# A change to a kernel

A Trainium2 kernel in Tile. Each change is traced through the code before it is run; then its result is given, and at the end why.

## The inputs

From the reference program:

~~~python
D_MODEL = 2048
BATCH = 1
SEQ = 256
DEPTH = 4
N_MIXERS = 3
EPS = 1e-6
BLOCK = 128
NEG_INF = -1e30
N_BUCKETS = 32
MAX_DISTANCE = 128
N_BIAS_HEADS = 32
MEM_LEN = 256
MEM_HEADS = 4
MEM_HEAD_DIM = 256
MEM_WIDTH = MEM_HEADS * MEM_HEAD_DIM
SELF_WIDTH = D_MODEL
BRANCH_WIDTH = SELF_WIDTH + MEM_WIDTH
A_HEADS = 16
A_Q_LORA = 1536
A_KV_LORA = 512
A_NOPE = 128
A_ROPE = 64
A_V = 128
ROPE_THETA = 10000.0
A_IN = A_Q_LORA + A_KV_LORA + A_ROPE + MEM_WIDTH + BRANCH_WIDTH
B_HEADS = N_BIAS_HEADS
B_KV_HEADS = 4
B_HEAD_DIM = 64
IDX_HEADS = 16
IDX_DIM = 64
IDX_TOPK_MAX = 256
B_IN = (B_HEADS * B_HEAD_DIM + 2 * B_KV_HEADS * B_HEAD_DIM + IDX_HEADS * IDX_DIM
        + IDX_DIM + IDX_HEADS + MEM_WIDTH + BRANCH_WIDTH)
C_HEADS = N_BIAS_HEADS
C_KV_HEADS = 4
C_HEAD_DIM = 64
WINDOW = 128
C_IN = C_HEADS * C_HEAD_DIM + 2 * C_KV_HEADS * C_HEAD_DIM + MEM_WIDTH + BRANCH_WIDTH
N_A = (DEPTH + 2) // 3
N_B = (DEPTH + 1) // 3
N_C = DEPTH // 3
_drawn_inputs = setup_inputs
def setup_inputs(seed: int = 0) -> dict:
    key = jax.random.key(seed)
    ks = jax.random.split(key, 16)
    nrm = jax.random.normal
    f32 = jnp.float32
    return {
        "x": nrm(ks[0], (BATCH, SEQ, D_MODEL), f32),
        "mem": nrm(ks[1], (BATCH, MEM_LEN, D_MODEL), f32),
        "norm_in": 1.0 + 0.02 * nrm(ks[2], (DEPTH, D_MODEL), f32),
        "final_norm": 1.0 + 0.02 * nrm(ks[3], (D_MODEL,), f32),
        "mem_norm": 1.0 + 0.02 * nrm(ks[4], (D_MODEL,), f32),
        "rel_bias": 0.2 * nrm(ks[5], (N_BUCKETS, N_BIAS_HEADS), f32),
        "w_in_a": nrm(ks[6], (N_A, D_MODEL, A_IN), f32) * D_MODEL ** -0.5,
        "a_q_norm": 1.0 + 0.02 * nrm(ks[7], (N_A, A_Q_LORA), f32),
        "w_uq": nrm(ks[8], (N_A, A_Q_LORA, A_HEADS * (A_NOPE + A_ROPE)), f32) * A_Q_LORA ** -0.5,
        "a_kv_norm": 1.0 + 0.02 * nrm(ks[9], (N_A, A_KV_LORA), f32),
        "w_ukv": nrm(ks[10], (N_A, A_KV_LORA, A_HEADS * (A_NOPE + A_V)), f32) * A_KV_LORA ** -0.5,
        "w_in_b": nrm(ks[11], (N_B, D_MODEL, B_IN), f32) * D_MODEL ** -0.5,
        "w_in_c": nrm(ks[12], (N_C, D_MODEL, C_IN), f32) * D_MODEL ** -0.5,
        "c_sinks": nrm(ks[13], (N_C, C_HEADS), f32),
        "w_mem_kv": nrm(ks[14], (DEPTH, D_MODEL, 2 * MEM_WIDTH), f32) * D_MODEL ** -0.5,
        "w_out": nrm(ks[15], (DEPTH, BRANCH_WIDTH, D_MODEL), f32) * BRANCH_WIDTH ** -0.5,
    }
def setup_inputs(seed=0):
    import zlib
    import numpy as np
    out = dict(_drawn_inputs(seed))
    spreads = {}
    factors = {'norm_in': 3.601,
     'final_norm': 2.943,
     'mem_norm': 8.0,
     'a_q_norm': 8.0,
     'a_kv_norm': 8.0,
     'c_sinks': 5.247}
    for name, (base, spread) in spreads.items():
        noise = np.random.default_rng([zlib.crc32(name.encode()), seed]).standard_normal(out[name].shape)
        drawn = base * np.exp(spread * noise) if base else spread * noise
        out[name] = __import__('jax').numpy.asarray(drawn.astype(out[name].dtype))
    for name, factor in factors.items():
        out[name] = (out[name] * factor).astype(out[name].dtype)
    return out
~~~

## The kernel

This version passes the check below.

~~~python
import math
from contextlib import ExitStack
import concourse.bass as bass
import concourse.tile as tile
from concourse import mybir
from concourse._compat import with_exitstack
F32 = mybir.dt.float32
F32R = mybir.dt.float32r
I32 = mybir.dt.int32
AF = mybir.ActivationFunctionType
OP = mybir.AluOpType
AX = mybir.AxisListType
P = 128
S = 256
D = 2048
EPS = 1e-6
NEG = -1e30
TAKEN = -3e38
BIG = 3e38
A_QL, A_KVL, A_ROPE, A_NOPE = 1536, 512, 64, 128
MEMW = 1024
ST = 2
N_TAB = 384
PQ, AUX, WR = 5, 3, 5
@with_exitstack
def kernel_body(ctx: ExitStack, tc: tile.TileContext, a: dict, out: bass.AP,
                             kinds=(0, 1, 2, 0)):
    nc = tc.nc
    depth = len(kinds)
    cst = ctx.enter_context(tc.tile_pool(name="cst", bufs=1))
    wp = ctx.enter_context(tc.tile_pool(name="wp", bufs=1))
    act = ctx.enter_context(tc.tile_pool(name="act", bufs=1))
    wk = ctx.enter_context(tc.tile_pool(name="wk", bufs=1))
    ps = ctx.enter_context(tc.tile_pool(name="ps", bufs=1, space=bass.MemoryType.PSUM))
    dr = ctx.enter_context(tc.tile_pool(name="dr", bufs=1, space=bass.MemoryType.DRAM))
    def misc(name, dt=F32):
        return ps.tile([P, 512], dt, name=name, tag="mp", bufs=4)
    def tmp(name, n=512, dt=F32):
        return wk.tile([P, n], dt, name=name, tag=f"t{n}", bufs=3)
    def small(name, n, dt=F32, bufs=None):
        return wk.tile([P, n], dt, name=name, tag=f"s{n}" if bufs is None else name,
                       bufs=bufs or 6)
    def f32(ap):
        return ap.bitcast(F32)
    def part_tile(dt=F32R):
        return wk.tile([P, 512], dt, name="hl", tag="hl", bufs=3)
    def copy_act(o, i, scale=1.0):
        nc.scalar.activation(o, i, AF.Copy, scale=scale)
    def split(hi, lo, src):
        copy_act(hi, src)
        nc.vector.tensor_sub(lo, src, f32(hi))
    x = [cst.tile([P, D], F32, name=f"x{t}") for t in range(2)]
    xin = a["x"].rearrange("b (t p) d -> t p (b d)", p=P)
    min_ = a["mem"].rearrange("b (t p) d -> t p (b d)", p=P)
    gvec = cst.tile([P, P], F32, name="gvec")
    nc.scalar.dma_start(gvec, a["l_norms"])
    def features(src, c, eng):
        q = act.tile([P, 4, S], F32, name="ft", tag="pq", bufs=PQ)
        for k in range(0, 4, 2):
            eng.dma_start(q[:, k:k + 2, :], src[:, 4 * c + k:4 * c + k + 2, :])
        return q
    mft = [features(a["l_mem"], c, nc.scalar) for c in range(2)]
    ident = cst.tile([P, P], F32, name="ident")
    nc.scalar.dma_start(ident, a["c_ident"])
    warm = small("warm", 2)
    nc.vector.memset(warm, 0.0)
    nc.scalar.activation(warm, warm, AF.Exp)
    identr = cst.tile([P, P], F32R, name="identr")
    nc.vector.tensor_copy(identr, ident)
    ones = cst.tile([P, P], F32, name="ones")
    nc.vector.memset(ones, 1.0)
    caus = cst.tile([P, S], F32, name="caus")
    cos = cst.tile([P, 2, A_ROPE], F32, name="cos")
    sin = cst.tile([P, 2, A_ROPE], F32, name="sin")
    nsink = cst.tile([P, 32], F32, name="nsink")
    def late_constants():
        for c in range(2):
            for t in range(2):
                cs = slice(c * 1024, (c + 1) * 1024)
                tc.keep_in_program_order(nc.sync.dma_start(x[t][:, cs], xin[t][:, cs]))
        tc.keep_in_program_order(nc.gpsimd.dma_start(caus, a["c_caus"]))
        tc.keep_in_program_order(nc.gpsimd.dma_start(cos, a["c_cos"].rearrange("(t p) d -> p t d", p=P)))
        tc.keep_in_program_order(nc.gpsimd.dma_start(sin, a["c_sin"].rearrange("(t p) d -> p t d", p=P)))
        sk = a["c_sinks"]
        tc.keep_in_program_order(nc.gpsimd.dma_start(
            nsink, bass.AP(tensor=sk.tensor, offset=sk.offset, ap=[[0, P], [1, 32]])))
        nc.vector.tensor_scalar(nsink, nsink, -1.0, None, op0=OP.mult)
    flat = [dr.tile([32, N_TAB], F32, name=f"flat{v}") for v in range(2)]
    tabs = [[dr.tile([P, 8, N_TAB], F32, name=f"tab{v}{g}") for g in range(4)] for v in range(2)]
    def bias_table(v):
        oh = wk.tile([32, N_TAB], F32, name="oh", tag="t512", bufs=3)
        nc.gpsimd.dma_start(oh, a["c_onehot"])
        rb = wk.tile([32, 32], F32, name="rb", tag="rb", bufs=1)
        nc.gpsimd.dma_start(rb, a["rel_bias"])
        mk = wk.tile([32, N_TAB], F32, name=f"mk{v}", tag="t512", bufs=3)
        nc.gpsimd.dma_start(mk, a["c_tabmask"][v])
        pt = misc("pt")
        nc.tensor.matmul(pt[:32, :N_TAB], rb, oh, start=True, stop=True)
        tb = act.tile([P, 2, 4, S], F32, name=f"tb{v}", tag="y", bufs=2)[:32, 0, :2, :].rearrange(
            "p a b -> p (a b)")[:, :N_TAB]
        nc.vector.tensor_add(tb, pt[:32, :N_TAB], mk)
        nc.gpsimd.dma_start(flat[v], tb)
    def table_copies(v, g):
        src = bass.AP(tensor=flat[v].tensor, offset=flat[v].offset + g * 8 * N_TAB,
                      ap=[[0, P], [1, 8 * N_TAB]])
        tc.keep_in_program_order(nc.gpsimd.dma_start(tabs[v][g].rearrange("p h n -> p (h n)"), src))
    def rsqrt_mean(dst, ssq, n):
        m = ssq.shape[-1]
        v = small("rv", m)
        nc.vector.tensor_scalar(v, ssq, 1.0 / n, EPS, op0=OP.mult, op1=OP.add)
        i0 = small("ri", m, I32)
        nc.vector.tensor_scalar(i0, v.bitcast(I32), 1, None, op0=OP.arith_shift_right)
        i1 = small("rj", m, I32)
        nc.vector.tensor_scalar(i1, i0, -1.0, float(0x5F3759DF), op0=OP.mult, op1=OP.add)
        y = i1.bitcast(F32)
        for it in range(3):
            u = small("ru", m)
            nc.vector.scalar_tensor_tensor(u, y, -0.5, y, op0=OP.mult, op1=OP.mult)
            w = small("rw", m)
            nc.vector.tensor_mul(w, u, v)
            y2 = dst if it == 2 else small("ry", m)
            nc.vector.scalar_tensor_tensor(y2, w, 1.5, y, op0=OP.add, op1=OP.mult)
            y = y2
    def spread(dst, cols):
        pr = misc("spr")
        for t in range(2):
            dg = wk.tile([P, S], F32, name="dg", tag="z", bufs=3)[:, :P]
            nc.vector.tensor_scalar(dg, ident, cols[:, t:t + 1], None, op0=OP.mult)
            nc.tensor.matmul(pr[:, t * P:(t + 1) * P], ones, dg, start=True, stop=True)
        nc.vector.tensor_copy(dst, pr[:, :S])
    def to_features(dst, t, src, gcol, n=4):
        tp = misc("tp")
        for j in range(n):
            nc.tensor.transpose(tp[:, j * P:(j + 1) * P], src[:, j * P:(j + 1) * P], ident)
        xg = tmp("xg")
        nc.vector.tensor_mul(xg[:, :n * P].rearrange("p (j c) -> p j c", j=n),
                             tp[:, :n * P].rearrange("p (j c) -> p j c", j=n),
                             gvec[:, gcol:gcol + n][:, :, None].to_broadcast([P, n, P]))
        sl = slice(t * P, (t + 1) * P)
        g3 = xg[:, :n * P].rearrange("p (j c) -> p j c", j=n)
        split(dst[:, 0, :n, sl], dst[:, 1, :n, sl], g3)
    def weighted_parts(dst, src, gcol):
        for k in range(4):
            g = gvec[:, gcol + k:gcol + k + 1]
            copy_act(dst[:, 0, k, :], src[:, k, :], scale=g)
            nc.vector.scalar_tensor_tensor(dst[:, 1, k, :], src[:, k, :], g, f32(dst)[:, 0, k, :],
                                           op0=OP.mult, op1=OP.subtract)
    def square_sum(col, src):
        junk = tmp("junk")
        nc.scalar.activation(junk[:, :src.shape[-1]], src, AF.Square, accum_out=col)
    def stage(w, k0, m, cols):
        n = cols[1] if len(cols) == 2 else cols[1] * cols[4]
        wr = wp.tile([P, ST * 512], F32, name="wr", tag="wr", bufs=WR)
        src = w[k0 * P:(k0 + m) * P, :].rearrange("(k p) n -> p k n", p=P)
        dst = wr[:, :m * n].rearrange("p (k n) -> p k n", k=m)
        if len(cols) == 2:
            nc.sync.dma_start(dst, src[:, :, cols[0]:cols[0] + n])
        else:
            c0, r, step, off, width = cols
            for k in range(m):
                nc.sync.dma_start(dst[:, k, :].rearrange("p (r c) -> p r c", r=r),
                                  src[:, k, c0:c0 + r * step].rearrange("p (r c) -> p r c", r=r)
                                  [:, :, off:off + width])
        return wr, n
    def parts_of(wr, c0, n):
        wh = wp.tile([P, 512], F32R, name="wh", tag="wh", bufs=3)
        wl = wp.tile([P, 512], F32R, name="wl", tag="wl", bufs=3)
        split(wh[:, :n], wl[:, :n], wr[:, c0:c0 + n])
        return wh, wl
    def rows_by(xt, kts, w, k0, cols, name, prepare=None):
        acc = [ps.tile([P, 512], F32, name=f"acc_{name}{t}", tag="acc", bufs=4) for t in range(2)]
        for s in range(0, kts, ST):
            m = min(ST, kts - s)
            wr, n = stage(w, k0 + s, m, cols)
            if prepare is not None and s % 4 == 0:
                prepare(s // 4)
            for k in range(m):
                wh, wl = parts_of(wr, k * n, n)
                q = xt[(s + k) // 4]
                for t in range(2):
                    xh, xl = (q[:, v, (s + k) % 4, t * P:(t + 1) * P] for v in range(2))
                    first, last = s + k == 0, s + k == kts - 1
                    nc.tensor.matmul(acc[t][:, :n], xh, wh[:, :n], start=first, stop=False)
                    nc.tensor.matmul(acc[t][:, :n], xh, wl[:, :n], start=False, stop=False)
                    nc.tensor.matmul(acc[t][:, :n], xl, wh[:, :n], start=False, stop=last)
        return acc
    def columns_by(xt, kts, w, k0, cols, name):
        acc = [ps.tile([P, 2, S], F32, name=f"acc_{name}{j}", tag="acc", bufs=4) for j in range(2)]
        for s in range(0, kts, 2 * ST):
            m = min(2 * ST, kts - s)
            wr, n = stage(w, k0 + s, m, cols)
            for k2 in range(0, m, 2):
                wh, wl = parts_of(wr, k2 * S, 2 * S)
                for k in range(2):
                    kt = s + k2 + k
                    q = xt[kt // 4]
                    first, last = kt == 0, kt == kts - 1
                    for j in range(2):
                        o = k * S + j * P
                        nc.tensor.matmul(acc[j], wh[:, o:o + P], q[:, :, kt % 4, :],
                                         start=first, stop=False)
                        nc.tensor.matmul(acc[j][:, 0, :], wl[:, o:o + P], q[:, 0, kt % 4, :],
                                         start=False, stop=last)
        return acc
    def total(acc, name="z"):
        z = wk.tile([P, S], F32, name=name, tag="z", bufs=3)
        copy_act(z, acc[:, 1, :])
        nc.vector.tensor_add(z, z, acc[:, 0, :])
        return z
    def head_parts(dst, acc):
        for j in range(2):
            copy_act(dst[:, 0, j, :], acc[j][:, 0, :])
            z = wk.tile([P, S], F32, name="zl", tag="z", bufs=3)
            nc.vector.tensor_sub(z, acc[j][:, 0, :], f32(dst)[:, 0, j, :])
            nc.vector.tensor_add(dst[:, 1, j, :], z, acc[j][:, 1, :])
    class Norm:
        def __init__(self, layer):
            self.layer = layer
            self.ss = small("xss", 8, bufs=2)
            self.at = []
        def chunk(self, c):
            q = act.tile([P, 2, 4, S], F32R, name="xT", tag="xT", bufs=4)
            self.at.append(q)
            if self.layer == 0:
                weighted_parts(q, features(a["l_x"], c, nc.sync), 64 + c * 4)
            for t in range(2):
                src = x[t][:, c * 512:(c + 1) * 512]
                if self.layer:
                    to_features(q, t, src, 64 + self.layer * 16 + c * 4)
                square_sum(self.ss[:, t * 4 + c:t * 4 + c + 1], src)
        def finish(self):
            s2 = small("xs2", 2)
            nc.vector.tensor_reduce(s2, self.ss.rearrange("p (t c) -> p t c", t=2), AX.X, OP.add)
            self.rstd = small("xr", 2, bufs=3)
            rsqrt_mean(self.rstd, s2, D)
            self.eighth = small("x8", 2, bufs=3)
            nc.vector.tensor_scalar(self.eighth, self.rstd, 0.125, None, op0=OP.mult)
            half = small("xh", 2)
            nc.vector.tensor_scalar(half, self.rstd, 0.5, None, op0=OP.mult)
            self.half = wk.tile([P, S], F32, name="half", tag="half", bufs=1)
            spread(self.half, half)
        def col(self, which, t):
            return getattr(self, which)[:, t:t + 1]
    mkT = [[dr.tile([P, 2, 2, S], F32R, name=f"mkT{i}{h}") for h in range(4)] for i in range(depth)]
    mv = [[dr.tile([P, 2, 2, 512], F32R, name=f"mv{i}{p}") for p in range(2)] for i in range(depth)]
    def memory():
        mrstd = cst.tile([P, 2], F32, name="mrstd")
        m16 = cst.tile([P, 2], F32, name="m16")
        mbc = act.tile([P, S], F32, name="mbc", tag="kr", bufs=1)
        mss = small("mss", 8, bufs=2)
        mT = [act.tile([P, 2, 4, S], F32R, name="mT", tag=f"big{c}") for c in range(4)]
        def prepare(c):
            if c < 2:
                mft.append(features(a["l_mem"], c + 2, nc.scalar))
            weighted_parts(mT[c], mft[c], c * 4)
        def row_scales():
            for c in range(4):
                q = act.tile([P, 2, 512], F32, name="mrow", tag="pq", bufs=PQ)
                for t in range(2):
                    tc.keep_in_program_order(
                        nc.sync.dma_start(q[:, t, :], min_[t][:, c * 512:(c + 1) * 512]))
                    square_sum(mss[:, t * 4 + c:t * 4 + c + 1], q[:, t, :])
            s2 = small("ms2", 2)
            nc.vector.tensor_reduce(s2, mss.rearrange("p (t c) -> p t c", t=2), AX.X, OP.add)
            rsqrt_mean(mrstd, s2, D)
            nc.vector.tensor_scalar(m16, mrstd, 0.0625, None, op0=OP.mult)
            spread(mbc, m16)
        def values(i, p_, acc):
            v = [act.tile([P, 2, 512], F32R, name="mv", tag="aux", bufs=AUX) for z in range(2)]
            for t in range(2):
                sc = mrstd[:, t:t + 1]
                copy_act(v[0][:, t, :], acc[t], scale=sc)
                nc.vector.scalar_tensor_tensor(v[1][:, t, :], acc[t], sc, f32(v[0])[:, t, :],
                                               op0=OP.mult, op1=OP.subtract)
            for z in range(2):
                nc.gpsimd.dma_start(mv[i][p_][:, z], v[z])
        def keys(i, h, acc):
            kT = act.tile([P, 2, 2, S], F32R, name="mkT", tag="pq", bufs=PQ)
            for j in range(2):
                z = total(acc[j])
                zs = wk.tile([P, S], F32, name="zs", tag="z", bufs=3)
                nc.vector.tensor_mul(zs, z, mbc)
                split(kT[:, 0, j, :], kT[:, 1, j, :], zs)
            nc.gpsimd.dma_start(mkT[i][h], kT)
        copies = [(v, g) for v in range(2) for g in range(4)]
        for i in range(depth):
            w = a["w_mem_kv"][i]
            for p_ in range(2):
                begins = i == p_ == 0
                acc = rows_by(mT, 16, w, 0, (MEMW + p_ * 512, 512), "mv", prepare if begins else None)
                if not begins:
                    values(i, p_, acc)
                for h in (2 * p_, 2 * p_ + 1):
                    acck = columns_by(mT, 16, w, 0, (h * 256, 256), "mk")
                    if begins and h == 0:
                        row_scales()
                        values(i, p_, acc)
                    keys(i, h, acck)
                if begins:
                    late_constants()
                step = 2 * i + p_
                if step == 0:
                    for c in range(4):
                        nm.chunk(c)
                    nm.finish()
                    bias_table(0)
                    bias_table(1)
                for c in copies[:2 if step == 1 else 1]:
                    table_copies(*c)
                copies = copies[2 if step == 1 else 1:]
    def transposed(dst, srcs):
        for i0 in range(0, len(srcs), 4):
            i1 = min(len(srcs), i0 + 4)
            tp = misc("tr", F32R)
            for i in range(i0, i1):
                nc.tensor.transpose(tp[:, (i - i0) * P:(i - i0 + 1) * P], srcs[i], identr)
            copy_act(dst(i0, i1), f32(tp)[:, :(i1 - i0) * P].rearrange("p (j c) -> p j c", c=P))
    def gate(nm, w, c0):
        gT = act.tile([P, 4, S], F32, name="gT", tag="gT", bufs=2)
        for h in range(2):
            acc = columns_by(nm.at, 16, w, 0, (c0 + h * S, S), "g")
            for j in range(2):
                z = total(acc[j])
                hz = wk.tile([P, S], F32, name="hz", tag="z", bufs=3)
                nc.vector.tensor_mul(hz, z, nm.half)
                th = wk.tile([P, S], F32, name="th", tag="e", bufs=4)
                nc.scalar.activation(th, hz, AF.Tanh)
                nc.vector.scalar_tensor_tensor(gT[:, 2 * h + j, :], th, 1.0, hz, op0=OP.add, op1=OP.mult)
        return gT
    def gated(y, o, gT, j):
        yt = tmp("yt")
        nc.vector.tensor_mul(yt, o, gT[:, j:j + 2, :].rearrange("p a b -> p (a b)"))
        y3 = yt.rearrange("p (a b) -> p a b", a=2)
        split(y[:, 0, j:j + 2, :], y[:, 1, j:j + 2, :], y3)
    def normalized(e, r, n):
        copy_act(e[:, :n], e[:, :n], scale=r)
    def weights_T(es, blocks):
        tp = misc("ptp")
        for i, (b, k) in enumerate(blocks):
            nc.tensor.transpose(tp[:, i * P:(i + 1) * P], es[b][:, k * P:(k + 1) * P], ident)
        return tp
    def attend(o, v, pT):
        nc.tensor.matmul(o, v[0], pT[:, :S], start=True, stop=False)
        nc.tensor.matmul(o[:, P:], v[1], pT[:, S:S + P], start=False, stop=True)
    def masked_softmax(score, bias, scale=None, nsk=None):
        es = []
        mn, sm = small("mn", 2), small("sm", 2)
        for b in range(2):
            n = (b + 1) * P
            sp = score(b)
            u = wk.tile([P, S], F32, name="u", tag="e", bufs=4)
            bi = bias(b, n)
            if b == 0:
                nc.vector.tensor_add(u[:, :n], sp[:, n:2 * n], bi)
                bi = u[:, :n]
            nc.vector.tensor_tensor_reduce(u[:, :n], sp[:, :n], bi, -1.0,
                                           nsk if nsk is not None else BIG,
                                           op0=OP.add, op1=OP.min, accum_out=mn[:, b:b + 1])
            e = wk.tile([P, S], F32, name="e", tag="e", bufs=4)
            if scale is None:
                nc.scalar.activation(e[:, :n], u[:, :n], AF.Exp, bias=mn[:, b:b + 1], scale=-1.0,
                                     accum_out=sm[:, b:b + 1])
            else:
                ms = small("ms", 2)
                nc.vector.tensor_mul(ms[:, :1], mn[:, b:b + 1], scale[0][:, b:b + 1])
                nc.scalar.activation(e[:, :n], u[:, :n], AF.Exp, bias=ms[:, :1],
                                     scale=scale[1][:, b:b + 1], accum_out=sm[:, b:b + 1])
            es.append(e)
        r = small("rc", 2)
        if nsk is not None:
            d = small("sd", 2)
            nc.vector.tensor_scalar(d, mn, nsk, None, op0=OP.subtract)
            e2 = small("se", 2)
            nc.scalar.activation(e2, d, AF.Exp)
            s3 = small("sa", 2)
            nc.vector.tensor_add(s3, sm, e2)
            nc.vector.reciprocal(r, s3)
        else:
            nc.vector.reciprocal(r, sm)
        for b in range(2):
            normalized(es[b], r[:, b:b + 1], (b + 1) * P)
        return weights_T(es, [(0, 0), (1, 0), (1, 1)])
    def memory_project(nm, i, w, mq0, g0, part):
        kT, qT = [], []
        v = [act.tile([P, 2, 512], F32R, name="mvr", tag="aux", bufs=AUX) for z in range(2)]
        for z in range(2):
            nc.gpsimd.dma_start(v[z], mv[i][part][:, z])
        for h in range(2):
            k = act.tile([P, 2, 2, S], F32R, name="mkr", tag="pq", bufs=PQ)
            nc.gpsimd.dma_start(k, mkT[i][2 * part + h])
            kT.append(k)
            acc = columns_by(nm.at, 16, w, 0, (mq0 + part * 512 + h * 256, 256), "mq")
            q = act.tile([P, 2, 2, S], F32R, name="mqT", tag="pq", bufs=PQ)
            head_parts(q, acc)
            qT.append(q)
        return nm, kT, v, qT, gate(nm, w, g0 + 2048 + part * 512)
    def memory_attend(nm, kT, v, qT, gT):
        y = act.tile([P, 2, 4, S], F32R, name="y", tag="y", bufs=2)
        for h in range(2):
            es = []
            mn, sm = small("mn", 2), small("sm", 2)
            for b in range(2):
                sp = misc("msp")
                qs = slice(b * P, (b + 1) * P)
                seq = [(qT[h][:, u, k, qs], kT[h][:, v_, k, :])
                       for k in range(2) for u, v_ in ((0, 0), (0, 1), (1, 0))]
                for n_, (l, r_) in enumerate(seq):
                    nc.tensor.matmul(sp[:, :S], l, r_, start=n_ == 0, stop=n_ == len(seq) - 1)
                nc.vector.tensor_reduce(mn[:, b:b + 1], sp[:, :S], AX.X, OP.max, negate=True)
                ms = small("ms", 2)
                nc.vector.tensor_mul(ms[:, :1], mn[:, b:b + 1], nm.col("rstd", b))
                e = wk.tile([P, S], F32, name="e", tag="e", bufs=4)
                nc.scalar.activation(e, sp[:, :S], AF.Exp, bias=ms[:, :1], scale=nm.col("rstd", b),
                                     accum_out=sm[:, b:b + 1])
                es.append(e)
            r = small("rc", 2)
            nc.vector.reciprocal(r, sm)
            for b in range(2):
                normalized(es[b], r[:, b:b + 1], S)
            tp = weights_T(es, [(0, 0), (1, 0), (0, 1), (1, 1)])
            pH, pL = (wk.tile([P, 512], F32R, name="pT", tag="pT", bufs=2) for z in range(2))
            split(pH, pL, tp)
            o = misc("mo")
            for j in range(2):
                c = (2 * h + j) * P
                seq = [(v[z][:, t, c:c + P], p_[:, t * S:(t + 1) * S])
                       for t in range(2) for z, p_ in ((0, pH), (0, pL), (1, pH))]
                for n_, (l, r_) in enumerate(seq):
                    nc.tensor.matmul(o[:, j * S:(j + 1) * S], l, r_, start=n_ == 0, stop=n_ == 5)
            gated(y, o, gT, 2 * h)
        return y
    def rope(dst, src, t, n):
        cb = cos[:, t, None, :].to_broadcast([P, n, A_ROPE])
        q = A_ROPE // 2
        rot = wk.tile([P, 4, A_ROPE], F32, name="rot", tag="rot", bufs=1)[:, :n]
        nc.vector.tensor_mul(rot[:, :, :q], src[:, :, q:], sin[:, t, None, :q].to_broadcast([P, n, q]))
        nc.vector.tensor_mul(rot[:, :, q:], src[:, :, :q], sin[:, t, None, q:].to_broadcast([P, n, q]))
        nc.vector.tensor_mul(dst, src, cb)
        nc.vector.tensor_add(dst, dst, rot)
    class Latent:
        def __init__(self, nm, i, j):
            self.nm, self.i, self.j = nm, i, j
            self.w = a["w_in_a"][j]
            self.mq0 = A_QL + A_KVL + A_ROPE
            self.g0 = self.mq0 + MEMW
        def first(self):
            nm, w, j = self.nm, self.w, self.j
            self.cT = [act.tile([P, 2, 4, S], F32R, name=f"cT{c}", tag=f"big{c}")
                       for c in range(4)]
            acc1 = rows_by(nm.at, 16, w, 0, (A_QL, 288), "kva")
            rows_ = act.tile([P, 2, 512], F32, name="ckv", tag="aux", bufs=AUX)
            for t in range(2):
                copy_act(rows_[:, t, :288], acc1[t][:, :288], scale=nm.col("rstd", t))
            acc2 = rows_by(nm.at, 16, w, 0, (A_QL + 288, 288), "kvb")
            ks = small("kss", 2, bufs=2)
            self.kr = act.tile([P, 2, S], F32R, name="kr", tag="kr", bufs=1)
            for t in range(2):
                copy_act(rows_[:, t, 288:], acc2[t][:, :224], scale=nm.col("rstd", t))
                square_sum(ks[:, t:t + 1], rows_[:, t, :])
                raw = wk.tile([P, S], F32, name="krw", tag="z", bufs=3)
                copy_act(raw[:, :A_ROPE], acc2[t][:, 224:288], scale=nm.col("rstd", t))
                kr = wk.tile([P, 1, A_ROPE], F32, name="krr", tag="krr", bufs=1)
                rope(kr, raw[:, None, :A_ROPE], t, 1)
                hl = wk.tile([P, 2, 2, A_ROPE], F32R, name="krh", tag="krh", bufs=1)
                for d in range(2):
                    split(hl[:, 0, d, :], hl[:, 1, d, :], kr[:, 0, :])
                transposed(lambda i0, i1: self.kr[:, i0:i1, t * P:(t + 1) * P],
                           [hl[:, v_].rearrange("p a b -> p (a b)") for v_ in range(2)])
            kvr = small("kvr", 2, bufs=3)
            rsqrt_mean(kvr, ks, A_KVL)
            for t in range(2):
                copy_act(rows_[:, t, :], rows_[:, t, :], scale=kvr[:, t:t + 1])
                to_features(self.cT[3], t, rows_[:, t, :], 56 + j * 4)
            sq = wk.tile([P, S], F32, name="cqs", tag="sco0", bufs=1)
            for c in range(6):
                acc = columns_by(nm.at, 16, w, 0, (c * 256, 256), "cq")
                for m in range(2):
                    n = 2 * c + m
                    z = total(acc[m])
                    s1 = sq if n == 0 else wk.tile([P, S], F32, name="cq1", tag="e", bufs=4)
                    nc.scalar.activation(s1, z, AF.Square)
                    if n:
                        nc.vector.tensor_add(sq, sq, s1)
                    gc = gvec[:, 32 + j * 12 + n:33 + j * 12 + n]
                    hi, lo = (self.cT[n // 4][:, v, n % 4, :] for v in range(2))
                    copy_act(hi, z, scale=gc)
                    nc.vector.scalar_tensor_tensor(lo, z, gc, f32(hi), op0=OP.mult, op1=OP.subtract)
            pr = misc("cqp")
            for t in range(2):
                nc.tensor.matmul(pr[:, t:t + 1], sq[:, t * P:(t + 1) * P], ones[:, :1], start=True, stop=True)
            s1 = small("cs1", 2)
            nc.vector.tensor_mul(s1, pr[:, :2], nm.rstd)
            s2 = small("cs2", 2)
            nc.vector.tensor_mul(s2, s1, nm.rstd)
            qn = small("qr", 2)
            rsqrt_mean(qn, s2, A_QL)
            qr = small("qx", 2)
            nc.vector.tensor_mul(qr, qn, nm.rstd)
            self.scale = small("qs", 2, bufs=2), small("qsn", 2, bufs=2)
            for z, sg in zip(self.scale, (1.0, -1.0)):
                nc.vector.tensor_scalar(z, qr, sg * (A_NOPE + A_ROPE) ** -0.5, None, op0=OP.mult)
        def project(self, g):
            j = self.j
            wq, wkv = a["w_uq"][j], a["w_ukv"][j]
            qn, kn = [], []
            qr = act.tile([P, 4, S], F32R, name="qrT", tag="aux", bufs=AUX)
            v = act.tile([P, 2, 512], F32, name="va", tag="aux", bufs=AUX)
            acc = rows_by(self.cT[:3], 12, wq, 0, (g * 768, 4, 192, A_NOPE, A_ROPE), "qr")
            for t in range(2):
                rr = wk.tile([P, 4, A_ROPE], F32, name="qrr", tag="z", bufs=3)
                rope(rr, acc[t][:, :S].rearrange("p (h d) -> p h d", h=4), t, 4)
                rs = wk.tile([P, 4, 2, A_ROPE], F32R, name="qrs", tag="qrs", bufs=1)
                split(rs[:, :, 0, :], rs[:, :, 1, :], rr)
                transposed(lambda i0, i1: qr[:, i0:i1, t * P:(t + 1) * P],
                           [rs[:, h].rearrange("p a b -> p (a b)") for h in range(4)])
            for half in range(2):
                acc = columns_by(self.cT[:3], 12, wq, 0, (g * 768 + half * 384, 2, 192, 0, A_NOPE), "qn")
                q = act.tile([P, 2, 2, S], F32R, name="qn", tag="pq", bufs=PQ)
                head_parts(q, acc)
                qn.append(q)
            for half in range(2):
                acc = columns_by(self.cT[3:], 4, wkv, 0, (g * 1024 + half * 512, 2, 256, 0, A_NOPE), "kn")
                k = act.tile([P, 2, 2, S], F32R, name="kn", tag="pq", bufs=PQ)
                head_parts(k, acc)
                kn.append(k)
            acc = rows_by(self.cT[3:], 4, wkv, 0, (g * 1024, 4, 256, A_NOPE, A_NOPE), "va")
            for t in range(2):
                copy_act(v[:, t, :], acc[t])
            return qn, qr, kn, v, gate(self.nm, self.w, self.g0 + g * 512)
        def attend(self, qn, qr, kn, v, gT):
            y = act.tile([P, 2, 4, S], F32R, name="y", tag="y", bufs=2)
            for h in range(4):
                def score(b):
                    sp = misc("sp")
                    qs = slice(b * P, (b + 1) * P)
                    q, k, z = qn[h // 2], kn[h // 2], h % 2
                    if b == 0:
                        seq = [(q[:, 0, z, qs], k[:, :, z, :P]), (q[:, 1, z, qs], k[:, :, z, :P]),
                               (qr[:, h, qs], self.kr[:, :, :P])]
                    else:
                        seq = [(q[:, 0, z, qs], k[:, 0, z, :]), (q[:, 0, z, qs], k[:, 1, z, :]),
                               (q[:, 1, z, qs], k[:, 0, z, :]),
                               (qr[:, h, qs], self.kr[:, 0, :]), (qr[:, h, qs], self.kr[:, 1, :])]
                    for n_, (l, r_) in enumerate(seq):
                        nc.tensor.matmul(sp[:, :S], l, r_, start=n_ == 0, stop=n_ == len(seq) - 1)
                    return sp
                tp = masked_softmax(score, lambda b, n: caus[:, S - n:], self.scale)
                pT = wk.tile([P, 512], F32, name="pT", tag="pT", bufs=2)
                copy_act(pT[:, :3 * P], tp[:, :3 * P])
                if h % 2 == 0:
                    o = misc("o")
                attend(o[:, (h % 2) * S:(h % 2 + 1) * S],
                       [v[:, t, h * P:(h + 1) * P] for t in range(2)], pT)
                if h % 2 == 1:
                    gated(y, o, gT, h - 1)
            return y
    class Grouped:
        def __init__(self, nm, i, sparse):
            self.nm, self.i, self.sparse = nm, i, sparse
            self.w = a["w_in_b"][0] if sparse else a["w_in_c"][0]
            self.kv0 = 2048
            self.mq0 = 2560 + (1104 if sparse else 0)
            self.g0 = self.mq0 + MEMW
        def first(self):
            nm, w = self.nm, self.w
            acc = rows_by(nm.at, 16, w, 0, (self.kv0, 512), "kv")
            self.k = act.tile([P, 4, 2, S], F32R, name="kd", tag="big0")
            vs = act.tile([P, 4, S], F32, name="vs", tag="aux", bufs=AUX)
            self.v, self.sel = vs[:, :2, :], vs[:, 2:, :]
            for t in range(2):
                sc = nm.col("rstd", t)
                self.dup(lambda i0, i1: self.k.rearrange("p g v s -> p (g v) s")
                         [:, i0:i1, t * P:(t + 1) * P], acc[t][:, :S], sc, 4)
                copy_act(self.v[:, t, :], acc[t][:, S:], scale=sc)
            if self.sparse:
                self.select()
            self.vz = [act.tile([P, 2, 9 * 64], F32R, name="vz", tag=f"big{1 + z}") for z in range(2)]
            for z in range(2):
                nc.gpsimd.memset(f32(self.vz[z]), 0.0)
            for t in range(2):
                hi, lo = (self.vz[z][:, t, 64:].rearrange("p (g c) -> p g c", c=P)[:, :, :64] for z in range(2))
                split(hi, lo, self.v[:, t, :].rearrange("p (g c) -> p g c", c=64))
        def dup(self, dst, src, sc, n):
            s3 = src.rearrange("p (g d) -> p g d", g=n)
            for g0 in range(0, n, 2):
                m = min(2, n - g0)
                hl = part_tile()[:].rearrange("p (g v e d) -> p g v e d", g=2, v=2, e=2)
                for d in range(2):
                    copy_act(hl[:, :m, 0, d, :], s3[:, g0:g0 + m], scale=sc)
                    nc.vector.scalar_tensor_tensor(hl[:, :m, 1, d, :], s3[:, g0:g0 + m], sc,
                                                   f32(hl)[:, :m, 0, d, :], op0=OP.mult, op1=OP.subtract)
                transposed(lambda i0, i1: dst(2 * g0 + i0, 2 * g0 + i1),
                           [hl[:, g, v].rearrange("p a b -> p (a b)")
                            for g in range(m) for v in range(2)])
        def stacked(self, dst, src, sc, n):
            s3 = src.rearrange("p (g d) -> p g d", g=n)
            for g0 in range(0, n, 4):
                hl = part_tile()[:].rearrange("p (g v d) -> p g v d", g=4, v=2)
                copy_act(hl[:, :, 0, :], s3[:, g0:g0 + 4], scale=sc)
                nc.vector.scalar_tensor_tensor(hl[:, :, 1, :], s3[:, g0:g0 + 4], sc, f32(hl)[:, :, 0, :],
                                               op0=OP.mult, op1=OP.subtract)
                transposed(lambda i0, i1: dst(g0 + i0, g0 + i1),
                           [hl[:, g].rearrange("p a b -> p (a b)") for g in range(4)])
        def select(self):
            nm, w = self.nm, self.w
            iqT = [act.tile([P, 8, S], F32R, name="iqT", tag=f"big{1 + z}") for z in range(2)]
            ikd = act.tile([P, 2, S], F32R, name="ikd", tag="kr", bufs=1)
            iw = small("iw", 32, bufs=2)
            h0 = 0
            for n in (8, 4, 4):
                cols = n * 64 + (80 if h0 == 12 else 0)
                acc = rows_by(nm.at, 16, w, 0, (2560 + h0 * 64, cols), "iq")
                for t in range(2):
                    sc = nm.col("rstd", t)
                    sl = slice(t * P, (t + 1) * P)
                    self.stacked(lambda i0, i1: iqT[h0 // 8][:, h0 % 8 + i0:h0 % 8 + i1, sl],
                                 acc[t][:, :n * 64], sc, n)
                    if h0 == 12:
                        self.dup(lambda i0, i1: ikd[:, i0:i1, sl], acc[t][:, 256:320], sc, 1)
                        copy_act(iw[:, t * 16:(t + 1) * 16], acc[t][:, 320:336], scale=sc)
                h0 += n
            nc.vector.tensor_scalar(iw, iw, 0.25, None, op0=OP.mult)
            for b in range(2):
                n = (b + 1) * P
                sco = [wk.tile([P, S], F32, name=f"sco{z}", tag=f"sco{z}", bufs=1) for z in range(2)]
                cur = 0
                for h in range(16):
                    sp = misc("isp")
                    for v in range(2):
                        nc.tensor.matmul(sp[:, :S], iqT[h // 8][:, h % 8, b * P:(b + 1) * P], ikd[:, v, :],
                                         start=v == 0, stop=v == 1)
                    rl = wk.tile([P, S], F32, name="rl", tag="e", bufs=4)
                    nc.scalar.activation(rl[:, :n], sp[:, :n], AF.Relu, scale=0.125)
                    c = iw[:, b * 16 + h:b * 16 + h + 1]
                    if h == 0:
                        nc.vector.tensor_scalar(sco[0][:, :n], rl[:, :n], c, None, op0=OP.mult)
                    else:
                        nc.vector.scalar_tensor_tensor(sco[1 - cur][:, :n], rl[:, :n], c,
                                                       sco[cur][:, :n], op0=OP.mult, op1=OP.add)
                        cur = 1 - cur
                nc.vector.tensor_add(sco[1 - cur][:, :n], sco[cur][:, :n], caus[:, S - n:])
                cur = 1 - cur
                for it in range(8):
                    m8 = small("m8", 8)
                    nc.vector.max(m8, sco[cur][:, :n])
                    nc.vector.match_replace(sco[1 - cur][:, :n], m8, sco[cur][:, :n], TAKEN)
                    cur = 1 - cur
                nc.vector.tensor_scalar(self.sel[:, b, :n], sco[cur][:, :n], -2e38, NEG,
                                        op0=OP.is_gt, op1=OP.mult)
        def project(self, g):
            nm = self.nm
            acc = rows_by(nm.at, 16, self.w, 0, (g * 512, 512), "q")
            q = [act.tile([P, 4, S], F32R, name="qS", tag="pq", bufs=PQ) for z in range(2)]
            for t in range(2):
                self.stacked(lambda i0, i1: q[i0 // 4][:, :, t * P:(t + 1) * P], acc[t],
                             nm.col("eighth", t), 8)
            bm = act.tile([P, 8, S], F32, name="bm", tag="big3")
            tab = tabs[0 if self.sparse else 1][g]
            nc.gpsimd.dma_start(bm, bass.AP(tensor=tab.tensor, offset=tab.offset + 127,
                                            ap=[[8 * N_TAB - 1, P], [N_TAB, 8], [1, S]]))
            return g, q, bm, gate(nm, self.w, self.g0 + g * 512)
        def attend(self, g, q, bm, gT):
            y = act.tile([P, 2, 4, S], F32R, name="y", tag="y", bufs=2)
            for h in range(8):
                def score(b):
                    sp = misc("sp")
                    qb = q[h // 4][:, h % 4, b * P:(b + 1) * P]
                    if b == 0:
                        nc.tensor.matmul(sp[:, :S], qb, self.k[:, g, :, :P], start=True, stop=True)
                    else:
                        for v in range(2):
                            nc.tensor.matmul(sp[:, :S], qb, self.k[:, g, v, :],
                                             start=v == 0, stop=v == 1)
                    return sp
                def bias(b, n):
                    bh = bm[:, h, S - n:]
                    if not self.sparse:
                        return bh
                    bs = wk.tile([P, S], F32, name="bs", tag="e", bufs=4)
                    nc.vector.tensor_add(bs[:, :n], bh, self.sel[:, b, :n])
                    return bs[:, :n]
                nsk = None if self.sparse else nsink[:, g * 8 + h:g * 8 + h + 1]
                tp = masked_softmax(score, bias, None, nsk)
                pH, pL = wk.tile([P, 512], F32R, name="pT", tag="pT", bufs=2), part_tile()
                split(pH[:, :3 * P], pL[:, :3 * P], tp[:, :3 * P])
                if h % 4 == 0:
                    o = misc("o")
                c0 = (h // 2 % 2) * S
                v0 = g * P + (64 if h % 2 == 0 else 0)
                for t in range(2):
                    ks = slice(t * S, t * S + S - t * P)
                    for n_, (z, p_) in enumerate(((0, pH), (0, pL), (1, pH))):
                        nc.tensor.matmul(o[:, c0 + t * P:c0 + S], self.vz[z][:, t, v0:v0 + P], p_[:, ks],
                                         start=h % 2 == t == n_ == 0, stop=h % 2 == t == 1 and n_ == 2)
                if h % 4 == 3:
                    gated(y, o, gT, (h // 4) * 2)
            return y
    nm = Norm(0)
    memory()
    for i in range(depth):
        kind = kinds[i]
        mixer = Latent(nm, i, kinds[:i].count(0)) if kind == 0 else Grouped(nm, i, kind == 1)
        mixer.first()
        nxt = Norm(i + 1) if i + 1 < depth else None
        def w_out(part, y, last):
            for c in range(4):
                acc = rows_by([y], 4, a["w_out"][i], part * 4, (c * 512, 512), "wo")
                for t in range(2):
                    xs = x[t][:, c * 512:(c + 1) * 512]
                    nc.vector.tensor_add(xs, xs, acc[t])
                if last and nxt is not None:
                    nxt.chunk(c)
                if last and nxt is None:
                    for t in range(2):
                        xs = x[t][:, c * 512:(c + 1) * 512]
                        square_sum(f4[:, t * 4 + c:t * 4 + c + 1], xs)
                        nc.vector.tensor_mul(xg[t][:, c * 512:(c + 1) * 512], xs, fg[:, c * 512:(c + 1) * 512])
        if nxt is None:
            f4 = small("fs4", 8, bufs=1)
        pending = None
        order = [4, 0, 1, 2, 3, 5]
        for n_, part in enumerate(order):
            if part >= 4:
                y = memory_attend(*memory_project(nm, i, mixer.w, mixer.mq0, mixer.g0, part - 4))
            else:
                y = mixer.attend(*mixer.project(part))
            if pending is not None:
                w_out(*pending, False)
            pending = (part, y)
        if nxt is None:
            fg = act.tile([P, D], F32, name="fg", tag="big2")
            fn = a["final_norm"]
            nc.gpsimd.dma_start(fg, bass.AP(tensor=fn.tensor, offset=fn.offset, ap=[[0, P], [1, D]]))
            xg = [act.tile([P, D], F32, name="xg", tag=f"big{t}") for t in range(2)]
        w_out(*pending, True)
        if nxt is not None:
            nxt.finish()
            nm = nxt
    ss = small("fss", 2)
    nc.vector.tensor_reduce(ss, f4.rearrange("p (t c) -> p t c", t=2), AX.X, OP.add)
    fr = small("fr", 2)
    rsqrt_mean(fr, ss, D)
    ov = out.rearrange("b (t p) d -> t p (b d)", p=P)
    for c in range(2):
        for t in range(2):
            cs = slice(c * 1024, (c + 1) * 1024)
            if t == 0:
                nc.vector.tensor_scalar(xg[t][:, cs], xg[t][:, cs], fr[:, t:t + 1], None, op0=OP.mult)
                nc.sync.dma_start(ov[t][:, cs], xg[t][:, cs])
            else:
                copy_act(xg[t][:, cs], xg[t][:, cs], scale=fr[:, t:t + 1])
                nc.scalar.dma_start(ov[t][:, cs], xg[t][:, cs])
def _constants():
    import numpy as np
    f = np.float32
    ident = np.eye(P, dtype=f)
    rel = np.maximum(255 - np.arange(N_TAB), 0)
    nf = np.maximum(rel, 1).astype(f)
    large = 16 + (np.log(nf / f(16)) / f(math.log(8.0)) * f(16)).astype(np.int32)
    bucket = np.where(rel < 16, rel, np.minimum(large, 31))
    onehot = (bucket[None, :] == np.arange(32)[:, None]).astype(f)
    r = 255 - np.arange(N_TAB)
    m0 = np.where(r < 0, f(NEG), f(0))
    m1 = np.where((r < 0) | (r >= 128), f(NEG), f(0))
    tabmask = np.stack([np.broadcast_to(m, (32, N_TAB)) for m in (m0, m1)]).astype(f)
    q, k = np.arange(P)[:, None], np.arange(S)[None, :]
    caus = np.where(k > q + P, f(NEG), f(0)).astype(f)
    inv = f(1.0) / (f(10000.0) ** (np.arange(0, A_ROPE, 2, dtype=f) / f(A_ROPE)))
    ang = np.arange(S, dtype=f)[:, None] * inv[None, :].astype(f)
    c, s = np.cos(ang).astype(f), np.sin(ang).astype(f)
    return {"c_ident": ident, "c_onehot": onehot, "c_tabmask": tabmask, "c_caus": caus,
            "c_cos": np.concatenate([c, c], 1), "c_sin": np.concatenate([-s, s], 1)}
def _laid_out(inputs):
    import numpy as np
    def features(v):
        return np.asarray(v)[0].T.reshape(D // P, P, S).transpose(1, 0, 2)
    norms = np.zeros((P, P), np.float32)
    for name, o in (("mem_norm", 0), ("a_q_norm", 32), ("a_kv_norm", 56), ("norm_in", 64)):
        v = np.asarray(inputs[name]).reshape(-1, P)
        norms[o:o + len(v)] = v
    return {"l_x": features(inputs["x"]), "l_mem": features(inputs["mem"]), "l_norms": norms.T}
_INS = ["x", "mem", "final_norm", "rel_bias", "w_in_a", "w_uq",
        "w_ukv", "w_in_b", "w_in_c", "c_sinks", "w_mem_kv", "w_out"]
def kernel(**inputs):
    import numpy as _np
    import concourse.bacc as _bacc
    import concourse.tile as _tile
    from concourse import mybir as _mybir
    from concourse.bass_utils import run_bass_kernel_spmd as _run
    nc = _bacc.Bacc("TRN2", target_bir_lowering=False, num_devices=1)
    arrays, args = {}, {}
    for name, v in ([(n, inputs[n]) for n in _INS] + list(_laid_out(inputs).items())
                    + list(_constants().items())):
        v = _np.ascontiguousarray(v)
        arrays[f"in_{name}_dram"] = v
        args[name] = nc.dram_tensor(f"in_{name}_dram", v.shape, _mybir.dt.from_np(v.dtype),
                                    kind="ExternalInput").ap()
    out = nc.dram_tensor("out_0_dram", (1, S, D), _mybir.dt.float32, kind="ExternalOutput").ap()
    with _tile.TileContext(nc, schedule_with_timeline_sim=True) as tc:
        kernel_body(tc, args, out)
    r = _run(nc, [arrays], core_ids=[0])
    return r.results[0]["out_0_dram"]
~~~

## The check

Each version is built for the chip and then run in the instruction-level simulator with its race detector on. The run must end, and the outputs must be finite and agree with the reference within bounds. A version can fail by a data race, a semaphore race, a deadlock, NaN or inf, wrong values, a read of memory that it has not written, or a refusal by the build. The simulator fills memory that was never written with NaN and refuses most reads of bytes that still belong to an earlier tile. Tile gives a tile its slot at its first write; tiles of one tag take their slots in the order in which the code first writes them, while other ready work may be reordered; a deadlock over slots is found when the kernel is built. The race detector takes semaphore waits and drains, with what follows from them, as order. Queue order serves between TensorE's matmuls and transposes, except in the row-tile case below; on another engine it does not order a compute instruction's write after an earlier compute instruction's read, whatever the distance. It also counts as data races, when nothing orders them, two engines on one PSUM bank and 32-partition quadrant, reads included; two matmuls from different row tiles of one tiling mode into one bank and quadrant; and two Pool instructions in which different Q7 cores both read or both write the same 16 partitions, the cores being counted from each operand's start partition. A wait on an engine's compute instruction covers its earlier compute instructions. Most reads of SBUF or PSUM bytes last written under another tensor's name are refused, padding included.

## Change 1, to the kernel above

~~~diff
--- before.py
+++ after.py
@@ -53,31 +53,30 @@
     xin = a["x"].rearrange("b (t p) d -> t p (b d)", p=P)
     min_ = a["mem"].rearrange("b (t p) d -> t p (b d)", p=P)
     gvec = cst.tile([P, P], F32, name="gvec")
-    nc.scalar.dma_start(gvec, a["l_norms"])
-    def features(src, c, eng):
+    tc.keep_in_program_order(nc.sync.dma_start(gvec, a["l_norms"]))
+    def features(src, c):
         q = act.tile([P, 4, S], F32, name="ft", tag="pq", bufs=PQ)
         for k in range(0, 4, 2):
-            eng.dma_start(q[:, k:k + 2, :], src[:, 4 * c + k:4 * c + k + 2, :])
+            tc.keep_in_program_order(
+                nc.sync.dma_start(q[:, k:k + 2, :], src[:, 4 * c + k:4 * c + k + 2, :]))
         return q
-    mft = [features(a["l_mem"], c, nc.scalar) for c in range(2)]
+    mft = [features(a["l_mem"], 0)]
     ident = cst.tile([P, P], F32, name="ident")
-    nc.scalar.dma_start(ident, a["c_ident"])
     warm = small("warm", 2)
     nc.vector.memset(warm, 0.0)
     nc.scalar.activation(warm, warm, AF.Exp)
     identr = cst.tile([P, P], F32R, name="identr")
-    nc.vector.tensor_copy(identr, ident)
     ones = cst.tile([P, P], F32, name="ones")
     nc.vector.memset(ones, 1.0)
     caus = cst.tile([P, S], F32, name="caus")
     cos = cst.tile([P, 2, A_ROPE], F32, name="cos")
     sin = cst.tile([P, 2, A_ROPE], F32, name="sin")
     nsink = cst.tile([P, 32], F32, name="nsink")
+    def first_rows(c):
+        for t in range(2):
+            cs = slice(c * 512, (c + 1) * 512)
+            tc.keep_in_program_order(nc.sync.dma_start(x[t][:, cs], xin[t][:, cs]))
     def late_constants():
-        for c in range(2):
-            for t in range(2):
-                cs = slice(c * 1024, (c + 1) * 1024)
-                tc.keep_in_program_order(nc.sync.dma_start(x[t][:, cs], xin[t][:, cs]))
         tc.keep_in_program_order(nc.gpsimd.dma_start(caus, a["c_caus"]))
         tc.keep_in_program_order(nc.gpsimd.dma_start(cos, a["c_cos"].rearrange("(t p) d -> p t d", p=P)))
         tc.keep_in_program_order(nc.gpsimd.dma_start(sin, a["c_sin"].rearrange("(t p) d -> p t d", p=P)))
@@ -194,13 +193,14 @@
                 for k in range(2):
                     kt = s + k2 + k
                     q = xt[kt // 4]
-                    first, last = kt == 0, kt == kts - 1
                     for j in range(2):
                         o = k * S + j * P
                         nc.tensor.matmul(acc[j], wh[:, o:o + P], q[:, :, kt % 4, :],
-                                         start=first, stop=False)
+                                         start=kt == 0, stop=False)
+                    for j in range(2):
+                        o = k * S + j * P
                         nc.tensor.matmul(acc[j][:, 0, :], wl[:, o:o + P], q[:, 0, kt % 4, :],
-                                         start=False, stop=last)
+                                         start=False, stop=kt == kts - 1)
         return acc
     def total(acc, name="z"):
         z = wk.tile([P, S], F32, name=name, tag="z", bufs=3)
@@ -222,7 +222,7 @@
             q = act.tile([P, 2, 4, S], F32R, name="xT", tag="xT", bufs=4)
             self.at.append(q)
             if self.layer == 0:
-                weighted_parts(q, features(a["l_x"], c, nc.sync), 64 + c * 4)
+                weighted_parts(q, features(a["l_x"], c), 64 + c * 4)
             for t in range(2):
                 src = x[t][:, c * 512:(c + 1) * 512]
                 if self.layer:
@@ -250,16 +250,22 @@
         mss = small("mss", 8, bufs=2)
         mT = [act.tile([P, 2, 4, S], F32R, name="mT", tag=f"big{c}") for c in range(4)]
         def prepare(c):
-            if c < 2:
-                mft.append(features(a["l_mem"], c + 2, nc.scalar))
+            if c < 3:
+                mft.append(features(a["l_mem"], c + 1))
+            if c == 1:
+                tc.keep_in_program_order(nc.sync.dma_start(ident, a["c_ident"]))
+                nc.vector.tensor_copy(identr, ident)
             weighted_parts(mT[c], mft[c], c * 4)
-        def row_scales():
+        def memory_rows(c):
+            q = act.tile([P, 2, 512], F32, name="mrow", tag="pq", bufs=PQ)
+            for t in range(2):
+                tc.keep_in_program_order(
+                    nc.sync.dma_start(q[:, t, :], min_[t][:, c * 512:(c + 1) * 512]))
+            return q
+        def row_scales(mrow):
             for c in range(4):
-                q = act.tile([P, 2, 512], F32, name="mrow", tag="pq", bufs=PQ)
                 for t in range(2):
-                    tc.keep_in_program_order(
-                        nc.sync.dma_start(q[:, t, :], min_[t][:, c * 512:(c + 1) * 512]))
-                    square_sum(mss[:, t * 4 + c:t * 4 + c + 1], q[:, t, :])
+                    square_sum(mss[:, t * 4 + c:t * 4 + c + 1], mrow[c][:, t, :])
             s2 = small("ms2", 2)
             nc.vector.tensor_reduce(s2, mss.rearrange("p (t c) -> p t c", t=2), AX.X, OP.add)
             rsqrt_mean(mrstd, s2, D)
@@ -288,23 +294,27 @@
             for p_ in range(2):
                 begins = i == p_ == 0
                 acc = rows_by(mT, 16, w, 0, (MEMW + p_ * 512, 512), "mv", prepare if begins else None)
-                if not begins:
+                if begins:
+                    mrow = [memory_rows(c) for c in range(4)]
+                else:
                     values(i, p_, acc)
                 for h in (2 * p_, 2 * p_ + 1):
                     acck = columns_by(mT, 16, w, 0, (h * 256, 256), "mk")
                     if begins and h == 0:
-                        row_scales()
+                        row_scales(mrow)
                         values(i, p_, acc)
                     keys(i, h, acck)
                 if begins:
                     late_constants()
                 step = 2 * i + p_
-                if step == 0:
-                    for c in range(4):
-                        nm.chunk(c)
-                    nm.finish()
+                if step == 1:
                     bias_table(0)
                     bias_table(1)
+                if 2 <= step < 6:
+                    first_rows(step - 2)
+                    nm.chunk(step - 2)
+                if step == 6:
+                    nm.finish()
                 for c in copies[:2 if step == 1 else 1]:
                     table_copies(*c)
                 copies = copies[2 if step == 1 else 1:]
~~~

### Trace

1. The hunks, in order.
 - Head: `gvec` and the `features` loads move to `nc.sync` with `keep_in_program_order`. `mft` starts with one tile, not two. The loads of `ident` and `identr` leave the head. `first_rows(c)` is added, and the `x` loads leave `late_constants`.
 - `columns_by`: the `wh` and `wl` matmuls are split into two `j` loops (tag "acc", PSUM).
 - `Norm.chunk`: `features` loses its engine argument (tag "pq").
 - `prepare`: loads one chunk ahead, and loads `ident` and `identr` at c == 1.
 - `memory_rows` and `row_scales`: the row loads are separated from the square sums (tag "pq").
 - The loop in `memory`: `mrow` is loaded after the first `rows_by`. `bias_table` moves from step 0 to step 1, `chunk` to steps 2 to 5, and `finish` to step 6. The `copies` lines stay as they were.

2. Head and `prepare`: does each `mft[c]` exist when it is used? `rows_by` calls `prepare(s // 4)` when `s % 4 == 0`. With ST = 2, s runs 0, 2, ..., 14, so c = 0, 1, 2, 3. Before the loop `mft` has one entry. `prepare(0)` appends chunk 1 and reads `mft[0]`; `prepare(1)` appends chunk 2 and reads `mft[1]`; `prepare(2)` appends chunk 3 and reads `mft[2]`; `prepare(3)` appends none and reads `mft[3]`. All four are present. `mT[c]` is written at s = 4c, and `q = xt[(s + k) // 4]` first reads it in that same trip, after the call. Closed.

3. Who writes `gvec` and `ident` before their first reads? `weighted_parts` in `prepare(0)` reads `gvec`, which the DMA in the head writes earlier in the code. `ident` is written in `prepare(1)`, inside the first `rows_by`. Its first other readers are the copy to `identr` on the next line and `spread(mbc, m16)` in `row_scales`, after the first `columns_by`. `identr` is read only in `transposed`, which belongs to the mixers. Tile orders these reads after their writes. Closed.

4. `columns_by`: can the new order break an accumulation group? `acc[0]` and `acc[1]` are two PSUM tiles of [P, 2, 256] fp32, 2048 bytes each, hence one bank each. At kt = 0 the matmul with `start=kt == 0` writes all 512 columns of its bank. The `wl` matmul follows with `start=False` onto columns 0 to 255, where the bits are set. The Trainium skill's page on PSUM says such a matmul accumulates there and that one with `first_mm` clears only its own bank, so the start on `acc[1]` leaves `acc[0]` alone. The middle kt and kt = 15 only add, and the last carries `stop`. All are TensorE writes in queue order with 128-row operands. Closed.

5. Tag "pq", PQ = 5: is there a cycle over slots? First writes run ft0, ft1, ft2, ft3, then mrow0 to mrow3. Five tiles fit as far as mrow0. mrow1 needs the slot of ft0, which `weighted_parts(mT[0], ...)` frees. mrow2 and mrow3 likewise follow the readers of ft1 and ft2. Each of those readers is earlier in the code and depends on no later row load. The first key tile `mkT` then takes the slot of ft3, freed by `prepare(3)`. The second follows `square_sum` on mrow0, a ScalarE operation that depends only on its load. `values(0, 0, acc)` comes after the first `columns_by`: `rows_by` holds two "acc" tiles and `columns_by` two more, which makes four of four. The next `columns_by` waits for two slots that `values` or `keys` frees, both emitted before it. No cycle is seen.

6. `x` and `chunk`: are all columns of `x` written before they are read? Steps run 0 to 7 with depth 4. `if 2 <= step < 6` gives c = 0, 1, 2, 3. `first_rows(c)` writes columns c*512 to c*512 + 511 of both tiles, and `nm.chunk(c)` then squares exactly those. All 2048 columns are covered by step 5. `nm.at` has four entries, and the eight columns of `ss` are filled before `finish` at step 6. `mixer.first()` runs only after `memory()`. Each chunk's `features` tile is a further "pq" tile, whose predecessors end in `keys` stores already emitted. Closed.

7. `bias_table` and `copies`: is the flat table written before each table copy? `bias_table(v)` is the only writer of `flat[v]`, by `nc.gpsimd.dma_start(flat[v], tb)`. `table_copies(v, g)` reads `flat[v]` through `src` and writes `tabs[v][g]`. The unchanged lines are `for c in copies[:2 if step == 1 else 1]: table_copies(*c)` and `copies = copies[2 if step == 1 else 1:]`; they run at every step, with no guard for step 0.
 - Step 0: `if step == 1` is false, so no `bias_table` has run. `copies[:1]` is [(0, 0)], so `table_copies(0, 0)` is emitted. It reads 8 × 384 fp32 values of `flat[0]`, rows 0 to 7, repeated over 128 rows.
 - Step 1: `bias_table(0)` and `bias_table(1)` run, then (0, 1) and (0, 2) are copied.
 - Step 2: (0, 3). Steps 3 to 6: (1, 0) to (1, 3). Step 7: none left.
 The count is still eight, but (0, 0) comes one step ahead of its source.

8. Could scheduling put the step-0 copy after the write? Dependencies follow the order in which the code states the accesses. The read of `flat[0]` comes first, so the later store in `bias_table(0)` would be a write after that read, never the producer of its data. No earlier line writes `flat[0]`: it is only created by `dr.tile`. The copy is not repeated later, since `copies` drops (0, 0). So the read finds memory without a writer on every schedule.

9. What would follow if that read were let through? `tabs[0][0]` would hold NaN, since unwritten memory is filled with NaN. `Grouped.project(0)` in layer 1 (sparse, `tabs[0 if self.sparse else 1][g]`) loads it into `bm`, and NaN would enter the softmax of eight heads. That consequence is later than the read itself.

10. Remaining places: `late_constants` still writes `caus`, `cos`, `sin` and `nsink` at step 0, ahead of the mixers. `tb` uses tag "y" at step 1, with no other user of that tag before layer 0. Neither adds a fault.

11. Weighing: the matmul regrouping, the "pq" reuse and the moved `x` loads close. The step-0 `table_copies(0, 0)` reads `flat[0]` before any write, and this is certain on every schedule. The forecast is a refusal for a read of never-written memory. NaN downstream is the less likely way for it to be reported.

Verdict before the run: it reads memory that it has not written, or goes out of bounds (chance of passing: 3 in 100).

### Result

The version produced NaN or inf.

~~~text
NonfiniteError: flat0_90 has 393216 nan elements, 100%
~~~

## Trying a fix

Step 7 of the trace found this fault: `flat0_90` is `flat[0]`, and 393216 is 128 × 8 × 384, the whole source of `table_copies(0, 0)`. A repair must start the copies at step 1, after `bias_table`, and still issue all eight.

~~~diff
--- before.py
+++ after.py
@@ -316,7 +316,8 @@
                 if step == 6:
                     nm.finish()
-                for c in copies[:2 if step == 1 else 1]:
-                    table_copies(*c)
-                copies = copies[2 if step == 1 else 1:]
+                if step >= 1:
+                    for c in copies[:2 if step == 1 else 1]:
+                        table_copies(*c)
+                    copies = copies[2 if step == 1 else 1:]
     def transposed(dst, srcs):
         for i0 in range(0, len(srcs), 4):
~~~

With the guard, step 0 leaves `copies` whole. Step 1 issues two copies after both flat tables are stored, and steps 2 to 7 issue one each: 2 + 6 = 8, all inside `memory()`. The last, (1, 3), is issued at step 7, before layer 2 reads it. No tile or slot is added. The remaining risk is a second fault among the moved loads that the NaN hid; their slots and writers appear sound, so passing is likely. Chance of passing: 93 in 100.

The patched version passed the check.

The run confirms that holding the copies back from step 0 removes the fault; the patched version was not run on a chip. The patch cures it: all eight copies follow both stores. "A repair must start the copies at step 1" is false: building `flat[0]` at step 0, ahead of that copy, is another place to mend. The patch gives up one copy at step 0 and moves the last to step 7. No hunk was tested alone.

## Why change 1 failed

The rule that decides the case is that, in straight code or unrolled Python loops, a read stated before its sole writer can never take that writer's data; it comes from the code and from Tile's ordering of conflicting accesses as the code states them. Before the change, `bias_table(0)` inside `if step == 0:` protected the copy. A chip would be harmed too (not run): `tabs[0][0]` would take whatever DRAM held and feed eight heads' biases in the sparse layer.

The trace in hindsight. The cause was reached; its reporting was not. Step 7 decided it by running the `copies` loop beside the moved guard, and step 8 closed off rescue by scheduling.

Step 11 went wrong on the form: "The forecast is a refusal for a read of never-written memory". The run reported NaN. Step 11 ranked that as "less likely" and supposed it downstream, while the run found it in the copy's source.

Steps 4, 5 and 6 hold on the regrouped matmuls, the "pq" slots and the columns of `x`. The patched version keeps all of these hunks and passes, which settles those doubts for the simulator, though for the hunks together and not for each alone.

To carry over. When a producer's call moves to a later trip of a loop, run every consumer in that loop by hand for the earlier trips, and check that each read there still has a write of its source stated before it.
